# Hybrid trunk layers: gated linear recurrence, short convolution, adaptive norms, gated FFN

A Trainium2 kernel in raw Bass, and a series of changes to it. Each change is traced through the code, then its result is given.

The kernel runs L layers over 576 token columns held in X, with each engine looping over l in its own block. Weights stream in pairs of 128-column tiles: the SP queue fills RAW[:, s], the scalar engine's split rounds it into WH, and the vector engine's split writes the remainder into WL. The PE sums three products (WH with high and low inputs, WL with high inputs) per k chunk, in two PSUM banks per tile. The semaphores raw_full, hi_done, lo_done and tile_done form the ring that reuses the two weight slots, and psum_free releases the PSUM slots. Norms pass from squares and a PE statistic through rstd to normalise and norm_round, which hand the chunks of NH and NL to the PE by norm_ready, while the WORK buffer is shared by many views in turn.

## The inputs

The reference program's inputs, by name, type and shape:

~~~text
x_prompt: float32 [1, 512, 1024]
x_sample: float32 [8, 8, 1024]
c_prompt: float32 [1, 1024]
c_sample: float32 [8, 1024]
state_lru_h: float32 [2, 8, 512]
state_lru_conv: float32 [2, 8, 3, 512]
state_sc_conv: float32 [2, 8, 2, 512]
state_ffn_conv: float32 [2, 8, 2, 2816]
w_ada: float32 [2, 1024, 6144]
b_ada: float32 [2, 6144]
norm1_g: float32 [2, 1024]
norm2_g: float32 [2, 1024]
w_in: float32 [2, 1024, 2560]
lru_conv_w: float32 [2, 4, 512]
lru_conv_b: float32 [2, 512]
lru_wa: float32 [2, 8, 64, 64]
lru_ba: float32 [2, 512]
lru_wx: float32 [2, 8, 64, 64]
lru_bx: float32 [2, 512]
lru_lambda: float32 [2, 512]
sc_conv_w: float32 [2, 3, 512]
w_out: float32 [2, 1024, 1024]
ffn_w_up: float32 [2, 1024, 5632]
ffn_conv_w: float32 [2, 3, 2816]
ffn_w_down: float32 [2, 2816, 1024]
final_g: float32 [1024]
~~~

## The kernel

This version passes the check below. Parts that the changes do not touch are left out, as marked.

~~~python
from contextlib import ExitStack
import concourse.bass as bass
from concourse import mybir
F32 = mybir.dt.float32
F32R = mybir.dt.float32r
ALU = mybir.AluOpType
ACT = mybir.ActivationFunctionType
P = 128
EPS = 1e-6
RG_C = 8.0
def hybrid_trunk_kernel(nc, a, o):
    L, D = a["w_ada"].shape[:2]
    SEQ = a["x_prompt"].shape[1]
    NB, TS = a["x_sample"].shape[:2]
    DH = a["lru_lambda"].shape[1]
    DFF = a["ffn_conv_w"].shape[2]
    HD = a["lru_wa"].shape[2]
    KX, KH, KF = D // P, DH // P, DFF // P
    HALF = (SEQ + NB * TS) // 2
    HP, HB = SEQ // 2, NB // 2
    HS = HALF - HP
    TOK = 2 * HALF
    PADS = 3
    SB0, SW = PADS + SEQ, PADS + TS
    PADW = SB0 + NB * SW
    NJ = 1 + NB
    GROUPS = [8, 8, KF - 16]
    NST_ = NB * TS
    assert (KX, KH, KF, HALF, NJ) == (8, 4, 22, 288, 9)
    V_BADA, V_N1, V_N2, V_CW, V_CB, V_BA, V_BX, V_LAM, V_SW = 0, 48, 56, 64, 80, 84, 88, 92, 96
    V_FW, V_SH, V_SLC, V_SSC, V_SF, V_SP, V_NSP, VN = 108, 174, 206, 302, 366, 718, 722, 726
    VT = [(0, 108, 4, 0), (1, 98, 4, 108), (2, 96, 4, 206), (3, 64, 4, 302),
          (4, 128, 5, 0), (5, 128, 5, 128), (6, 96, 5, 256)]
    N_LCS, N_SCS, N_HS, N_LCP, N_SCP, N_HP, N_FP, N_FS, NN = 0, 96, 160, 192, 204, 212, 216, 260, 612
    NST = [(0, 96), (96, 96), (192, 68), (260, 128), (388, 128), (516, 96)]
    NSO = [("lru_conv_s", 0, 0, 96, 0), ("sc_conv_s", 1, 0, 64, 0), ("lru_h_s", 1, 64, 32, 0),
# ... lines 37 to 39 left out
    T_CS, T_HS, T_BS, T_GL, T_WOUT = 4, 8, 12, 16, 20
    T_UP, T_DN = [28, 52, 76], [44, 68, 88]
    TL, PL = 96, 48
    MOD_SH1, MOD_G1, MOD_SH2, MOD_SC2, MOD_G2 = 0, 16, 24, 32, 40
    MOD_SC1 = 8
    with ExitStack() as ctx:
        def sb(name, shape, dt=F32):
            return ctx.enter_context(nc.sbuf_tensor(name, shape, dt))
        def sem(name):
            return ctx.enter_context(nc.semaphore(name))
        X = sb("X", [P, KX, 2, HALF])
        NH = sb("norm_hi", [P, KX, 2, HALF], F32R)
        NL = sb("norm_lo", [P, KX, 2, HALF], F32R)
        MH = sb("mid_hi", [P, 8, 2, HALF], F32R)
        ML = sb("mid_lo", [P, 8, 2, HALF], F32R)
        RAW = sb("w_raw", [P, 2, 8, 256])
        WH = sb("w_hi", [P, 2, 8, 256], F32R)
        WL = sb("w_lo", [P, 2, 8, 256], F32R)
        AW = sb("ada_w", [P, 2048])
        CT = sb("silu_c", [P, KX, 32])
        VEC = sb("vec", [P, L, VN])
        CUR = sb("vec_now", [P, VN])
        MOD = sb("mod", [P, 6 * KX, NJ])
        GS = sb("gain", [P, KX, NJ])
        BNEXT = sb("bias_next", [P, 16])
        ADS = sb("ada_rows", [P, 512])
        BLK = sb("gate_w", [P, 2, KH, P])
        IDN = sb("ident", [P, P])
        ONE = sb("ones", [P, P])
        AVG = sb("avg", [P, 1])
        EPST = sb("eps", [P, 1])
        STD = sb("std", [P, 6])
        RST = sb("rstd", [P, 6])
        FG = sb("final_gain", [P, KX])
        NS = sb("new_states", [P, NN])
        SMALL = sb("small", [P, 160])
        XTMP = sb("x_tmp", [P, 2, NST_])
        WORK = sb("work", [P, 15 * PADW])
        def wk(i):
            return WORK[:, i * PADW:(i + 1) * PADW]
        CIN = [wk(0), wk(1)]
        XC = [wk(2 + c) for c in range(KH)]
        Z = [wk(6 + c) for c in range(KH)]
        TR, TI, TT = wk(10), wk(11), wk(12)
        HID = [wk(13), wk(14)]
        UC, GE = [wk(2), wk(3)], [wk(4), wk(5)]
        ACC = wk(14)[:, 0:TOK]
        SQ = [wk(11)[:, 0:TOK], wk(12)[:, 0:TOK]]
        SQ0 = [NS[:, 0:TOK], CUR[:, 0:TOK]]
        RSS = wk(4)[:, 0:TOK]
        T1 = [wk(3)[:, 0:TOK], wk(5)[:, 0:TOK]]
        DIAG = WORK[:, 13 * PADW:13 * PADW + 6 * P].rearrange("p (i n) -> p i n", i=6)
        NSR = WORK[:, 7 * PADW:7 * PADW + 6 * P].rearrange("p (i n) -> p i n", i=6)
        XROW = WORK[:, 0:6 * D].rearrange("p (a n) -> p a n", a=6)
        VROW = WORK[:, 6 * D:6 * D + 15 * P].rearrange("p (a n) -> p a n", a=15)
        RAWF = [RAW[:, i].rearrange("p k n -> p (k n)") for i in range(2)]
        EARLY = [(AW[:], None), (RAWF[0], None), (RAWF[1], None), (WORK[:, 0:2048], None), (WORK[:, 2048:4096], None),
                 (WORK[:, 4096:6144], None), (AW[:], 0), (WORK[:, 0:2048], 3)]
        YROW = [RAW[:, i // 2].rearrange("p k n -> p (k n)")[:, (i % 2) * D:(i % 2 + 1) * D] for i in range(4)] \
            + [AW[:, 0:D], AW[:, D:2 * D]]
        PS = ctx.enter_context(nc.psum_tensor("ps", [P, 8, 512], F32))
        B_R, B_I, B_MISC, B_ADA = 4, 5, 6, 7
        def halves(t):
            return t[:, 0:TOK].rearrange("p (h n) -> p h n", h=2)
        def pr(t3):
            return t3[:, :, 0:HP]
        def sm(t3):
            return t3[:, :, HP:HALF].rearrange("p h (b t) -> p h b t", t=TS)
        def pp(t):
            return t[:, PADS:SB0].rearrange("p (h n) -> p h n", h=2)
        def spad(t):
            return t[:, SB0:PADW].rearrange("p (b n) -> p b n", b=NB)
        def sp4(t):
            return t[:, SB0:PADW].rearrange("p (h b n) -> p h b n", h=2, b=HB)[:, :, :, PADS:SW]
        def slot(s):
            return PS[:, 2 * s:2 * s + 2, 0:HALF]
        def perseq(v):
            return v.rearrange("p (h b u) -> p h b u", h=2, u=1).broadcast_to([P, 2, HB, TS])
        def token_tiles():
            return [(i, i // 2, (i % 2) * P, P) if i < 4 else (i, i - 4, HP, HS) for i in range(6)]
# ... lines 120 to 141 left out
        NVEC = 16 * L
        block = ctx.enter_context(nc.Block())
        def done(l, t):
            return l * TL + t + 5
        def read(l, t):
            return l * (TL // 2) + t // 2 + 2
# ... lines 148 to 165 left out
            def load(p, s, src):
                src = src.rearrange("o (k p) c -> p (o k) c", p=P)
                sp.wait_ge(lo_done, p + 1)
                sp.dma_start(RAW[:, s, 0:src.shape[1], :], src).then_inc(raw_full[s], 16)
# ... lines 170 to 205 left out
            def ada_load(n, l, r, k):
                chunk = l * KX + k
                pool.wait_ge(ada_slices, n + 1)
                pool.dma_start(AW[:], a["w_ada"].rearrange("l (k p) c -> (l k) p c", p=P)
                               [bass.ds(chunk, 1), :, r * 2048:(r + 1) * 2048]
                               .rearrange("o p c -> p (o c)")).then_inc(ada_w_full, 16)
# ... lines 212 to 223 left out
        def _(pe):
            T = nc.tensor
# ... lines 226 to 228 left out
            def chunk(i, s, k, xh, xl, start, stop):
                r, c = i // 2, (i % 2) * P
                for h in range(2):
                    out = PS[:, 2 * s + h, 0:HALF]
                    T.matmul(out, WH[:, r, k, c:c + P], xh[:, k, h, :], start=start, stop=False)
                    T.matmul(out, WH[:, r, k, c:c + P], xl[:, k, h, :], start=False, stop=False)
                    last = T.matmul(out, WL[:, r, k, c:c + P], xh[:, k, h, :], start=False, stop=stop)
                return last
            def tile(pair, i, xh, xl, order, ready=None):
                if i % 2 == 0:
                    pe.wait_ge(lo_done, pair + (i // 2 + 3))
                pe.wait_ge(psum_free[i % 2], pair + (i // 2 + 1))
                for j, k in enumerate(order):
                    if ready is not None:
                        pe.wait_ge(ready[0], ready[1] + (j + 1))
                    last = chunk(i, i % 2, k, xh, xl, j == 0, j == len(order) - 1)
                last.then_inc(tile_done, 1)
            def first_quad(pair, ready, rs):
                for k in range(KX):
                    pe.wait_ge(norm_ready, ready + (k + 1))
                    for i in range(4):
                        if k == 0:
                            if i % 2 == 0:
                                pe.wait_ge(lo_done, pair + (i // 2 + 3))
                            if i < 2:
                                pe.wait_ge(psum_free[i], pair + 1)
                            if i == 3:
                                pe.wait_ge(rs_copied, rs)
                        last = chunk(i, i, k, NH, NL, k == 0, k == KX - 1)
                        if k == KX - 1:
                            last.then_inc(tile_done, 1)
            def ada_slice(n, k):
                src = EARLY[k][0] if n is None else AW
                if n is None:
                    pe.wait_ge(early_full[k], 16)
                else:
                    pe.wait_ge(ada_w_full, (n - KX) * 16 + 16)
                for g in range(4):
                    last = T.matmul(PS[32 * g:32 * g + 32, B_ADA, :], CT[:, k, :], src[:, g * 512:(g + 1) * 512],
                                    start=(k == 0), stop=(k == KX - 1))
                last.then_inc(ada_slices, 1)
            def ada_turn(m):
                pe.wait_ge(ada_rows_ready, m)
                for q in range(4):
                    last = T.transpose(PS[:, B_MISC, q * P:(q + 1) * P], ADS[:, q * P:(q + 1) * P], IDN[:])
                last.then_inc(ada_cols_done, 1)
            def norm_stats(m):
                pe.wait_ge(acc_ready, m)
                for i, h, t0, w in token_tiles():
                    last = T.matmul(PS[0:w, B_ADA, i:i + 1], ACC[:, h * HALF + t0:h * HALF + t0 + w], AVG[:],
                                    start=True, stop=True)
                last.then_inc(stat_done, 1)
            def norm_spread(m):
                pe.wait_ge(diag_ready, m)
                for i, h, t0, w in token_tiles():
                    last = T.matmul(PS[:, 6 + h, t0:t0 + w], ONE[0:w, :], DIAG[0:w, i, 0:w], start=True, stop=True)
                last.then_inc(rs_done, 1)
# ... lines 286 to 291 left out
                    pe.wait_ge(x_ready, k - 1)
                for i, h, t0, w in token_tiles():
                    last = T.transpose(PS[:, 2 * (k % 2) + h, t0:t0 + w], XROW[0:w, i, k * P:(k + 1) * P], IDN[0:w, 0:w])
                last.then_inc(x_cols, 1)
            norm_stats(1)
            pe.wait_ge(c_ready, 1)
            pe.wait_ge(std_ready, 1)
            for k in range(KX):
                ada_slice(None, k)
                if k == 3:
                    pe.wait_ge(v_in, 16 * NVEC)
                    for l in range(L):
                        if l:
# ... lines 305 to 308 left out
            ada_turn(1)
            pe.wait_ge(mod_ready, 1)
            norm_spread(1)
            with pe.Fori(0, L) as l:
                first_quad(l * PL, l * 16, l * 2 + 1)
                for t in range(4, T_UP[0]):
# ... lines 315 to 317 left out
                        tile(l * PL + t // 4 * 2, t % 4, MH, ML, [4, 5, 6, 7, 0, 1, 2, 3],
                             (mid_ready, l * 30) if t == T_WOUT else None)
                    if t in (12, 20):
                        if t == 12:
                            pe.wait_ge(gate_read, l * 8 + 4)
                        ada_turn(l * 3 + (2 if t == 12 else 3))
                    i, k = (t - 4) // 8, (t - 4) % 8
                    if t == 4:
                        pe.wait_ge(psum_free[1], l * PL + 3)
                    if k == 0:
                        pe.wait_ge(ada_rows_ready, l * 3 + (i + 1))
                    ada_slice(l * 24 + (8 + 8 * i + k), k)
                    if t in (9, 11, 13, 15):
                        c = (t - 9) // 2
                        pe.wait_ge(xc_ready, l * 4 + (c + 1))
                        if c == 0:
                            pe.wait_ge(blk_full, l * 64 + 64)
                        else:
                            if c == 2:
                                pe.wait_ge(mod_ready, l * 3 + 2)
                            pe.wait_ge(gate_read, l * 8 + 2 * c)
                        for m, b in ((0, B_R), (1, B_I)):
                            T.matmul(PS[:, b, :], BLK[:, m, c, :], XC[c][:, PADS:SB0], start=True, stop=True)
                            T.matmul(PS[:, B_MISC, m * NST_:(m + 1) * NST_], BLK[:, m, c, :],
                                     spad(XC[c])[:, :, PADS:SW], start=True, stop=True).then_inc(gate_done, 1)
                pe.wait_ge(ada_rows_ready, l * 3 + 4)
                norm_stats(l * 2 + 2)
                pe.wait_ge(mod_ready, l * 3 + 3)
                norm_spread(l * 2 + 2)
                first_quad(l * PL + T_UP[0] // 2, l * 16 + 8, l * 2 + 2)
                made = 8
                for g, K in enumerate(GROUPS):
# ... lines 350 to 358 left out
                    if g == 2:
                        pe.wait_ge(ns_ready, l + 1)
                        pe.wait_ge(mod_ready, l * 3 + 4)
                        for i, (c0, n) in enumerate(NST):
# ... lines 363 to 381 left out
        def _(act):
            A = nc.scalar.activation
            act.sem_inc(ns_out, 16)
            for l in range(L):
                def rows(name):
                    return a[name][l].rearrange("(k p) -> k p", p=P)
# ... lines 388 to 400 left out
            def split(l, n, q=0):
                s = n % 2
                act.wait_ge(raw_full[s], l * (8 * PL) + q * 16 + 16 * (n // 2 + 1))
                act.wait_ge(tile_done, l * TL + q * 4 + (2 * n + 2))
                A(WH[:, s], RAW[:, s], ACT.Copy).then_inc(hi_done, 1)
            def ada_rows(m, first=False):
                act.wait_ge(ada_slices, m * 8 + 1)
                if not first:
                    act.wait_ge(ada_cols_done, m - 1)
                A(ADS[:], PS[:, B_ADA, :], ACT.Copy).then_inc(ada_rows_ready, 1)
            def std(m):
                act.wait_ge(stat_done, m)
                A(STD[:, 0:4], PS[:, B_ADA, 0:4], ACT.Sqrt, bias=EPST[:])
                A(STD[0:HS, 4:6], PS[0:HS, B_ADA, 4:6], ACT.Sqrt, bias=EPST[0:HS, :]).then_inc(std_ready, 1)
            def square(n, m, sq=SQ):
                act.wait_ge(x_ready, n + (m + 1))
                A(halves(sq[m % 2]), X[:, m], ACT.Square).then_inc(sq_ready, 1)
            def norm_round(m, n, sh):
                act.wait_ge(t1_ready, n + 1)
                A(halves(RSS), PS[:, 6:8, 0:HALF], ACT.Copy).then_inc(rs_copied, 1)
                for k in range(KX):
                    act.wait_ge(t1_ready, n + (k + 1))
                    A(pr(NH[:, k]), pr(halves(T1[k % 2])), ACT.Identity, scale=GS[:, k, 0:1], bias=MOD[:, sh + k, 0:1])
                    act.wait_ge(norm_f, n + (k + 1))
                    A(NH[:, k, :, HP:HALF], halves(HID[k % 2])[:, :, HP:HALF], ACT.Copy).then_inc(norm_hi, 1)
            act.wait_ge(c_cols, 1)
            A(SMALL[:, 0:72], PS[:, B_MISC, 0:72], ACT.Sigmoid).then_inc(c_sig, 1)
            for k in range(KX):
                square(0, k, SQ0)
            std(1)
            for l in range(L):
                act.wait_ge(v_cols, l + 1)
                A(VEC[:, l, 0:366], PS[:, 4, 0:366], ACT.Copy).then_inc(v_ready, 1)
                A(VEC[:, l, 366:718], PS[:, 5, 0:352], ACT.Copy).then_inc(v_ready, 1)
            act.wait_ge(v_ready, 2 * L)
            for l in range(L):
                A(SMALL[:, 80 + 4 * l:84 + 4 * l], VEC[:, l, V_LAM:V_LAM + 4], ACT.Abs).then_inc(act_step, 1)
            act.wait_ge(act_step, L)
            A(SMALL[:, 88:96], SMALL[:, 80:88], ACT.Exp, scale=-1.0).then_inc(lam_e, 1)
            ada_rows(1, first=True)
            with act.Fori(0, L) as l:
                split(l, 0)
                norm_round(l * 2 + 1, l * 16, MOD_SH1)
                split(l, 1)
                for c in range(KH):
                    act.wait_ge(tile_done, done(l, c))
                    if c >= 2:
                        act.wait_ge(xc_ready, l * 4 + (c - 1))
                    A(pp(CIN[c % 2]), pr(slot(c)), ACT.Copy)
                    A(sp4(CIN[c % 2]), sm(slot(c)), ACT.Copy).then_inc(psum_free[c % 2], 1)
                    if c == 1:
                        split(l, 2)
                split(l, 3)
                act.wait_ge(ns_out, l * (16 * len(NSO)) + 16)
                for c in range(KH):
                    act.wait_ge(tile_done, done(l, T_CS + c))
                    A(pp(Z[c]), pr(slot(c % 2)), ACT.Copy)
                    A(sp4(Z[c]), sm(slot(c % 2)), ACT.Copy).then_inc(psum_free[c % 2], 1)
                    if c == 1:
                        split(l, 4)
                split(l, 5)
                def gates(c):
# ... lines 463 to 471 left out
                    A(TT[:, PADS:], TR[:, PADS:], ACT.Tanh, scale=CUR[:, V_SP + c:V_SP + c + 1])
                    A(TR[:, PADS:], TR[:, PADS:], ACT.Exp, scale=CUR[:, V_NSP + c:V_NSP + c + 1]).then_inc(lru_act, 1)
                    act.wait_ge(m2_ready, l * 4 + (c + 1))
                    A(TT[:, PADS:], TT[:, PADS:], ACT.Sqrt).then_inc(lru_act, 1)
                def sc_round(c):
                    act.wait_ge(psum_free[c % 2], read(l, T_BS + c))
                    A(MH[:, 4 + c], halves(HID[c % 2]), ACT.Copy).then_inc(prod_hi, 1)
# ... lines 479 to 491 left out
                for c in range(KH):
                    act.wait_ge(tile_done, done(l, T_GL + c))
                    if c >= 2:
                        act.wait_ge(lru_prod, l * 4 + (c - 1))
                    A(CIN[c % 2][:, PADS:PADS + TOK].rearrange("p (h n) -> p h n", h=2), slot(c % 2),
                      ACT.Gelu_apprx_tanh).then_inc(psum_free[c % 2], 1)
                    if c == 1:
                        split(l, 10)
                    act.wait_ge(lru_prod, l * 4 + (c + 1))
                    A(MH[:, c], halves(HID[c % 2]), ACT.Copy).then_inc(prod_hi, 1)
                ada_rows(l * 3 + 3)
                split(l, 11)
                act.preload_act_table(ACT.Sqrt)
                for m in range(KX):
                    if m == 7:
                        ada_rows(l * 3 + 4)
                    square(l * 16 + 8, m)
                    if m in (1, 3, 5):
                        split(l, 12 + m // 2)
                std(l * 2 + 2)
                norm_round(l * 2 + 2, l * 16 + 8, MOD_SH2)
                made = 0
                for g, K in enumerate(GROUPS):
                    act.preload_act_table(ACT.Gelu_apprx_tanh)
                    with act.Fori(0, K // 2) as q:
                        split(l, T_UP[g] // 2 + 1, q)
                        for e in range(2):
                            act.wait_ge(tile_done, l * TL + q * 4 + (T_UP[g] + e + 5))
                            A(pp(CIN[e]), pr(slot(e)), ACT.Copy)
                            A(sp4(CIN[e]), sm(slot(e)), ACT.Copy).then_inc(psum_free[e], 1)
                        split(l, T_UP[g] // 2 + 2, q)
                        for e in range(2):
                            act.wait_ge(conv_out, l * KF + q * 2 + (made + e + 1))
                            A(GE[e][:, PADS:], UC[e][:, PADS:], ACT.Gelu_apprx_tanh).then_inc(gelu_out, 1)
                        for e in range(2):
                            act.wait_ge(psum_free[e], l * PL + q * 2 + (T_UP[g] // 2 + 3))
                            A(MH[:, bass.ds(q * 2 + e, 1)].rearrange("p o h n -> p (o h) n"), halves(HID[e]), ACT.Copy)\
                                .then_inc(prod_hi, 1)
                    nd = T_DN[g] // 2
                    split(l, nd + 1)
                    if g < 2:
                        for n in range(nd + 2, nd + 5):
                            split(l, n)
                    else:
                        act.preload_act_table(ACT.Sqrt)
                        for m in range(KX):
# ... lines 538 to 540 left out
                            if m == 4:
                                act.wait_ge(ns_rows, l + 1)
                                for i, (c0, n) in enumerate(NST):
                                    A(NSR[0:n, i, :], PS[0:n, B_MISC if i < 4 else B_R, (i % 4) * P:(i % 4 + 1) * P],
                                      ACT.Copy).then_inc(ns_read, 1)
                        std(l * 2 + 3)
                        act.wait_ge(ns_read, l * 6 + 6)
# ... lines 548 to 562 left out
        def _(dve):
            V = nc.vector
            class Steps:
                base, n = 0, 0
                def __call__(self, ins):
                    ins.then_inc(dve_step, 1)
                    self.n += 1
                    dve.wait_ge(dve_step, self.base + self.n)
# ... lines 571 to 574 left out
            def split(l, n, q=0):
                s = n % 2
                dve.wait_ge(hi_done, l * PL + q * 2 + (n + 1))
                V.tensor_tensor(WL[:, s], RAW[:, s], WH[:, s].bitcast(F32), ALU.subtract).then_inc(lo_done, 1)
            def low(dst_lo, src, hi, signal):
                V.tensor_tensor(dst_lo, src, hi.bitcast(F32), ALU.subtract).then_inc(signal, 1)
            def product(row, g2, g4, src, signal):
                V.tensor_tensor(pr(halves(row)), g2, pr(src), ALU.mult)
                V.tensor_tensor(sm(halves(row)), g4, sm(src), ALU.mult).then_inc(signal, 1)
            def modulation(m, c0, bias):
                dve.wait_ge(ada_cols_done, m)
                out = MOD[:, c0:c0 + 16, :].rearrange("p (g q) j -> p g q j", g=4)
                src = PS[:, B_MISC, :].rearrange("p (q g j) -> p g q j", q=4, g=4)[:, :, :, 0:NJ]
                b = bias.rearrange("p (g q u) -> p g q u", g=4, u=1).broadcast_to([P, 4, 4, NJ])
                V.tensor_tensor(out, src, b, ALU.add).then_inc(mod_ready, 1)
            def gains(c0, v):
                step(V.tensor_scalar(GS[:], MOD[:, c0:c0 + KX, :], 1.0, None, ALU.add))
                g = CUR[:, v:v + KX].rearrange("p (k u) -> p k u", u=1).broadcast_to([P, KX, NJ])
                step(V.tensor_tensor(GS[:], GS[:], g, ALU.mult))
            def sum_square(n, m, sq=SQ):
                dve.wait_ge(sq_ready, n + (m + 1))
                if m == 0:
                    ins = V.tensor_copy(ACC, sq[0])
                else:
                    ins = V.tensor_tensor(ACC, ACC, sq[m % 2], ALU.add)
                if m < KX - 1:
                    step(ins)
                else:
                    ins.then_inc(acc_ready, 1)
            def rstd(m):
                dve.wait_ge(std_ready, m)
                step(V.reciprocal(RST[:], STD[:]))
                V.tensor_tensor(DIAG, IDN[:].rearrange("p (u n) -> p u n", u=1).broadcast_to([P, 6, P]),
                                RST[:].rearrange("p (i u) -> p i u", u=1).broadcast_to([P, 6, P]),
                                ALU.mult).then_inc(diag_ready, 1)
            def normalise(m, n, sh):
                def scaled(k):
                    rs = PS[:, 6:8, 0:HALF] if k == 0 else halves(RSS)
                    V.tensor_tensor(halves(T1[k % 2]), X[:, k], rs, ALU.mult).then_inc(t1_ready, 1)
                    dve.wait_ge(t1_ready, n + (k + 1))
                dve.wait_ge(rs_done, m)
                scaled(0)
                for k in range(KX):
                    f, t = halves(HID[k % 2]), halves(T1[k % 2])
                    V.tensor_tensor(sm(f), sm(t), perseq(GS[:, k, 1:NJ]), ALU.mult)
                    step(V.tensor_scalar(pr(f), pr(t), GS[:, k, 0:1], MOD[:, sh + k, 0:1], ALU.mult, ALU.add))
                    V.tensor_tensor(sm(f), sm(f), perseq(MOD[:, sh + k, 1:NJ]), ALU.add).then_inc(norm_f, 1)
                    if 0 < k < KX - 1:
                        scaled(k + 1)
                    dve.wait_ge(norm_hi, n + (k + 1))
                    low(NL[:, k], halves(HID[k % 2]), NH[:, k], norm_ready)
                    if k == 0:
                        dve.wait_ge(rs_copied, m)
                        scaled(1)
            def residual(wait, s, xm, mod, free, signal=None):
                dve.wait_ge(tile_done, wait)
                V.scalar_tensor_tensor(out=pr(xm), in0=pr(slot(s)), scalar=mod(0, 1), in1=pr(xm),
                                       op0=ALU.mult, op1=ALU.add)
                tmp = XTMP[:, s].rearrange("p (h b t) -> p h b t", h=2, t=TS)
                V.tensor_tensor(tmp, sm(slot(s)), perseq(mod(1, NJ)), ALU.mult).then_inc(psum_free[s], 1)
                dve.wait_ge(psum_free[s], free)
                ins = V.tensor_tensor(sm(xm), sm(xm), tmp, ALU.add)
                if signal is None:
                    step(ins)
                else:
                    ins.then_inc(signal, 1)
            def conv3(out, row, w):
                step(V.tensor_scalar(out[:, PADS:], row[:, PADS:], w(2), None, ALU.mult))
                for k in range(2):
                    ins = V.scalar_tensor_tensor(out=out[:, PADS:], in0=row[:, k + 1:PADW - 2 + k], scalar=w(k),
                                                 in1=out[:, PADS:], op0=ALU.mult, op1=ALU.add)
                    if k == 0:
                        step(ins)
                return ins
# ... lines 649 to 653 left out
                                 SMALL[:, 8:72].rearrange("p (b k) -> p k b", k=KX), ALU.mult))
            V.tensor_copy(FG[:], PS[:, B_MISC, 72:80]).then_inc(c_ready, 1)
            for k in range(KX):
                dve.wait_ge(x_cols, k + 1)
                V.tensor_copy(X[:, k], slot(k % 2)).then_inc(x_ready, 1)
                if k:
                    sum_square(0, k - 1, SQ0)
            sum_square(0, KX - 1, SQ0)
            dve.wait_ge(lam_e, 1)
            rstd(1)
            E, Zs, Z2, Q, M0 = (SMALL[:, c:c + 8] for c in (88, 96, 104, 112, 120))
            step(V.tensor_scalar(Q, E, 2.0, None, ALU.add))
            step(V.reciprocal(Q, Q))
            step(V.tensor_tensor(Zs, E, Q, ALU.mult))
            step(V.tensor_tensor(Z2, Zs, Zs, ALU.mult))
            step(V.tensor_scalar(Q, Z2, 1.0 / 17, None, ALU.mult))
# ... lines 670 to 683 left out
                step(V.memset(spad(row)[:, :, 0:PADS], 0.0))
            before = step.n
            with dve.Fori(0, L) as l:
                step.base, step.n = l * DVE_STEPS + before, 0
                after = l * -1 + (L - 1)
                step(V.tensor_copy(CUR[:], VEC[:, bass.ds(l, 1), :].rearrange("p o n -> p (o n)")))
                dve.wait_ge(mod_ready, l * 3 + 1)
                gains(MOD_SC1, V_N1)
                split(l, 0)
                normalise(l * 2 + 1, l * 16, MOD_SH1)
                split(l, 1)
                slc = CUR[:, V_SLC:V_SLC + 96].rearrange("p (b k c) -> p b k c", k=3, c=KH)
                nlcs = NS[:, N_LCS:N_LCS + 96].rearrange("p (b k c) -> p b k c", k=3, c=KH)
                nlcp = NS[:, N_LCP:N_LCP + 12].rearrange("p (k c) -> p k c", c=KH)
                for c in range(KH):
                    row, s = CIN[c % 2], c % 2
                    step(V.tensor_copy(spad(row)[:, :, 0:3], slc[:, :, :, c]))
                    dve.wait_ge(psum_free[s], read(l, c))
                    V.tensor_copy(nlcp[:, :, c], row[:, SB0 - 3:SB0])
                    V.tensor_copy(nlcs[:, :, :, c], spad(row)[:, :, SW - 3:SW])
# ... lines 704 to 706 left out
                    for k in range(3):
                        ins = V.scalar_tensor_tensor(out=out, in0=row[:, k:PADW - 3 + k], scalar=cw[k], in1=out,
                                                     op0=ALU.mult, op1=ALU.add)
                        if k < 2:
                            step(ins)
                    ins.then_inc(xc_ready, 1)
                    if c == 1:
                        split(l, 2)
# ... lines 715 to 722 left out
                def c_times_h(c):
                    s = c % 2
                    dve.wait_ge(psum_free[s], read(l, T_CS + c))
                    dve.wait_ge(tile_done, done(l, T_HS + c))
                    V.tensor_tensor(pp(Z[c]), pp(Z[c]), pr(slot(s)), ALU.mult)
                    V.tensor_tensor(sp4(Z[c]), sp4(Z[c]), sm(slot(s)), ALU.mult).then_inc(psum_free[s], 1)
                    dve.wait_ge(psum_free[s], read(l, T_HS + c))
                    V.tensor_copy(NS[:, N_SCP:N_SCP + 8].rearrange("p (k c) -> p k c", c=KH)[:, :, c], Z[c][:, SB0 - 2:SB0])
                    V.tensor_copy(NS[:, N_SCS:N_SCS + 64].rearrange("p (b k c) -> p b k c", k=2, c=KH)[:, :, :, c],
                                  spad(Z[c])[:, :, SW - 2:SW])
                def lru_m2(c):
                    dve.wait_ge(lru_act, l * 8 + (2 * c + 1))
                    step(V.tensor_tensor(CIN[1][:, PADS:], TR[:, PADS:], TR[:, PADS:], ALU.mult))
                    V.scalar_tensor_tensor(out=TT[:, PADS:], in0=CIN[1][:, PADS:], scalar=1.0, in1=TT[:, PADS:],
                                           op0=ALU.add, op1=ALU.mult).then_inc(m2_ready, 1)
                    step(V.tensor_tensor(TI[:, PADS:], TI[:, PADS:], XC[c][:, PADS:], ALU.mult))
# ... lines 739 to 751 left out
                def short_conv(c):
                    s = c % 2
                    step(conv3(CIN[0], Z[c], lambda k: CUR[:, V_SW + 4 * k + c:V_SW + 4 * k + c + 1]))
                    dve.wait_ge(tile_done, done(l, T_BS + c))
                    product(HID[s], pp(CIN[0]), sp4(CIN[0]), slot(s), psum_free[s])
                    dve.wait_ge(prod_hi, l * 30 + (c + 1))
                    low(ML[:, 4 + c], halves(HID[s]), MH[:, 4 + c], mid_ready)
# ... lines 759 to 779 left out
                for c in range(KH):
                    s = c % 2
                    dve.wait_ge(psum_free[s], read(l, T_GL + c))
                    gl = CIN[s][:, PADS:PADS + TOK].rearrange("p (h n) -> p h n", h=2)
                    product(HID[s], pp(XC[c]), sp4(XC[c]), gl, lru_prod)
                    if c == 1:
                        split(l, 10)
                    dve.wait_ge(prod_hi, l * 30 + (c + 5))
                    low(ML[:, c], halves(HID[s]), MH[:, c], mid_ready)
                split(l, 11)
                for m in range(KX):
                    residual(done(l, T_WOUT + m), m % 2, X[:, m], lambda a_, b_, m=m: MOD[:, MOD_G1 + m, a_:b_],
                             read(l, T_WOUT + m), x_ready)
                    if m == 0:
                        modulation(l * 3 + 3, 32, CUR[:, 32:48])
                        dve.wait_ge(mod_ready, l * 3 + 3)
                        gains(MOD_SC2, V_N2)
                    else:
                        sum_square(l * 16 + 8, m - 1)
                    if m in (1, 3, 5):
                        split(l, 12 + m // 2)
                sum_square(l * 16 + 8, KX - 1)
                step(V.tensor_copy(BNEXT[:], VEC[:, bass.ds(after, 1), 0:16].rearrange("p o n -> p (o n)")))
                rstd(l * 2 + 2)
                normalise(l * 2 + 2, l * 16 + 8, MOD_SH2)
                ssf = CUR[:, V_SF:V_SF + 352].rearrange("p (b k m) -> p b k m", k=2, m=KF)
                nfs = NS[:, N_FS:N_FS + 352].rearrange("p (b k m) -> p b k m", k=2, m=KF)
                nfp = NS[:, N_FP:N_FP + 44].rearrange("p (k m) -> p k m", m=KF)
                def up_quad(g, q, made, v_slot):
                    split(l, T_UP[g] // 2 + 1, q)
                    for e in range(2):
                        row = CIN[e]
                        ch = bass.ds(q * 2 + (made + e), 1)
                        step(V.tensor_copy(spad(row)[:, :, 1:3], ssf[:, :, :, ch].rearrange("p b k o -> p b (k o)")))
                        dve.wait_ge(psum_free[e], l * PL + q * 2 + (T_UP[g] // 2 + 2))
                        V.tensor_copy(nfp[:, :, ch].rearrange("p k o -> p (k o)"), row[:, SB0 - 2:SB0])
                        V.tensor_copy(nfs[:, :, :, ch].rearrange("p b k o -> p b (k o)"), spad(row)[:, :, SW - 2:SW])
                        conv3(UC[e], row, lambda k: CUR[:, bass.ds(q * 2 + (V_FW + KF * k + made + e), 1)])\
                            .then_inc(conv_out, 1)
                    split(l, T_UP[g] // 2 + 2, q)
                    for e in range(2):
                        dve.wait_ge(tile_done, l * TL + q * 4 + (T_UP[g] + 2 + e + 5))
                        dve.wait_ge(gelu_out, l * KF + q * 2 + (made + e + 1))
                        product(HID[e], pp(GE[e]), sp4(GE[e]), slot(v_slot + e), psum_free[e])
                        dve.wait_ge(prod_hi, l * 30 + q * 2 + (8 + made + e + 1))
                        mid = bass.ds(q * 2 + e, 1)
                        low(ML[:, mid].rearrange("p o h n -> p (o h) n"), halves(HID[e]),
                            MH[:, mid].rearrange("p o h n -> p (o h) n"), mid_ready)
                made = 0
                for g, K in enumerate(GROUPS):
# ... lines 830 to 852 left out
                                         .rearrange("p o j -> p (o j)"),
                                         l * PL + q * 2 + (T_DN[g] // 2 + e // 2 + 2))
                            assert step.n == 4
                        step.base, step.n = base, at + 8
                    else:
                        V.tensor_copy(XTMP[:, 0, 0:1], NS[:, 0:1]).then_inc(ns_ready, 1)
                        dve.wait_ge(ns_ready, l + 1)
                        split(l, nd + 1)
                        for m in range(KX):
                            residual(done(l, T_DN[g] + m), m % 2, X[:, m], lambda a_, b_, m=m: MOD[:, MOD_G2 + m, a_:b_],
                                     read(l, T_DN[g] + m), x_ready)
                            if m:
                                sum_square(l * 16 + 16, m - 1)
# ... lines 866 to 880 left out
UP_STEPS = 6
DVE_STEPS = 180
_OUT = ["y_prompt", "y_sample", "new_lru_h_p", "new_lru_conv_p", "new_sc_conv_p", "new_ffn_conv_p",
        "new_lru_h_s", "new_lru_conv_s", "new_sc_conv_s", "new_ffn_conv_s"]
_INS = ["x_prompt", "x_sample", "c_prompt", "c_sample", "state_lru_h", "state_lru_conv", "state_sc_conv",
# ... lines 886 to 888 left out
def kernel(**inputs):
# ... lines 890 to 894 left out
    for name in _INS:
        arrays["in_" + name] = x = np.ascontiguousarray(inputs[name])
        a[name] = nc.dram_tensor("in_" + name, x.shape, mybir.dt.from_np(x.dtype), kind="ExternalInput").ap()
    L, DB, _, DH = inputs["state_lru_conv"].shape
    DFF = inputs["state_ffn_conv"].shape[3]
# ... lines 900 to 902 left out
    for name, shape in zip(_OUT, shapes):
        o[name] = nc.dram_tensor("out_" + name, tuple(shape), F32, kind="ExternalOutput").ap()
# ... lines 905 to 908 left out
~~~

## The check

Each version is built for the chip and then run in the instruction-level simulator with its race detector on. The run must end, and the outputs must be finite and agree with the reference within bounds. A version can fail by a data race (a PSUM bank conflict among them), a semaphore race, a deadlock, NaN or inf, wrong values, a read of memory that it has not written, or a refusal by the build. The simulator fills memory that was never written with NaN and refuses most reads of bytes that still belong to an earlier tile.

## Change 1, to the kernel above

~~~diff
--- before.py
+++ after.py
@@ -85,7 +85,6 @@
         UC, GE = [wk(2), wk(3)], [wk(4), wk(5)]
         ACC = wk(14)[:, 0:TOK]
         SQ = [wk(11)[:, 0:TOK], wk(12)[:, 0:TOK]]
-        SQ0 = [NS[:, 0:TOK], CUR[:, 0:TOK]]
         RSS = wk(4)[:, 0:TOK]
         T1 = [wk(3)[:, 0:TOK], wk(5)[:, 0:TOK]]
         DIAG = WORK[:, 13 * PADW:13 * PADW + 6 * P].rearrange("p (i n) -> p i n", i=6)
@@ -262,7 +261,7 @@
                 if n is None:
                     pe.wait_ge(early_full[k], 16)
                 else:
-                    pe.wait_ge(ada_w_full, (n - KX) * 16 + 16)
+                    pe.wait_ge(ada_w_full, n * 16 + 16)
                 for g in range(4):
                     last = T.matmul(PS[32 * g:32 * g + 32, B_ADA, :], CT[:, k, :], src[:, g * 512:(g + 1) * 512],
                                     start=(k == 0), stop=(k == KX - 1))
@@ -295,7 +294,6 @@
                 last.then_inc(x_cols, 1)
             norm_stats(1)
             pe.wait_ge(c_ready, 1)
-            pe.wait_ge(std_ready, 1)
             for k in range(KX):
                 ada_slice(None, k)
                 if k == 3:
@@ -321,12 +319,13 @@
                         if t == 12:
                             pe.wait_ge(gate_read, l * 8 + 4)
                         ada_turn(l * 3 + (2 if t == 12 else 3))
-                    i, k = (t - 4) // 8, (t - 4) % 8
-                    if t == 4:
-                        pe.wait_ge(psum_free[1], l * PL + 3)
-                    if k == 0:
-                        pe.wait_ge(ada_rows_ready, l * 3 + (i + 1))
-                    ada_slice(l * 24 + (8 + 8 * i + k), k)
+                    if True:
+                        i, k = (t - 4) // 8, (t - 4) % 8
+                        if t == 4:
+                            pe.wait_ge(psum_free[1], l * PL + 3)
+                        if k == 0:
+                            pe.wait_ge(ada_rows_ready, l * 3 + (i + 1))
+                        ada_slice(l * 24 + (8 + 8 * i + k), k)
                     if t in (9, 11, 13, 15):
                         c = (t - 9) // 2
                         pe.wait_ge(xc_ready, l * 4 + (c + 1))
@@ -412,9 +411,9 @@
                 act.wait_ge(stat_done, m)
                 A(STD[:, 0:4], PS[:, B_ADA, 0:4], ACT.Sqrt, bias=EPST[:])
                 A(STD[0:HS, 4:6], PS[0:HS, B_ADA, 4:6], ACT.Sqrt, bias=EPST[0:HS, :]).then_inc(std_ready, 1)
-            def square(n, m, sq=SQ):
+            def square(n, m):
                 act.wait_ge(x_ready, n + (m + 1))
-                A(halves(sq[m % 2]), X[:, m], ACT.Square).then_inc(sq_ready, 1)
+                A(halves(SQ[m % 2]), X[:, m], ACT.Square).then_inc(sq_ready, 1)
             def norm_round(m, n, sh):
                 act.wait_ge(t1_ready, n + 1)
                 A(halves(RSS), PS[:, 6:8, 0:HALF], ACT.Copy).then_inc(rs_copied, 1)
@@ -426,7 +425,7 @@
             act.wait_ge(c_cols, 1)
             A(SMALL[:, 0:72], PS[:, B_MISC, 0:72], ACT.Sigmoid).then_inc(c_sig, 1)
             for k in range(KX):
-                square(0, k, SQ0)
+                square(0, k)
             std(1)
             for l in range(L):
                 act.wait_ge(v_cols, l + 1)
@@ -587,16 +586,17 @@
                 src = PS[:, B_MISC, :].rearrange("p (q g j) -> p g q j", q=4, g=4)[:, :, :, 0:NJ]
                 b = bias.rearrange("p (g q u) -> p g q u", g=4, u=1).broadcast_to([P, 4, 4, NJ])
                 V.tensor_tensor(out, src, b, ALU.add).then_inc(mod_ready, 1)
+                dve.wait_ge(mod_ready, m)
             def gains(c0, v):
                 step(V.tensor_scalar(GS[:], MOD[:, c0:c0 + KX, :], 1.0, None, ALU.add))
                 g = CUR[:, v:v + KX].rearrange("p (k u) -> p k u", u=1).broadcast_to([P, KX, NJ])
                 step(V.tensor_tensor(GS[:], GS[:], g, ALU.mult))
-            def sum_square(n, m, sq=SQ):
+            def sum_square(n, m):
                 dve.wait_ge(sq_ready, n + (m + 1))
                 if m == 0:
-                    ins = V.tensor_copy(ACC, sq[0])
+                    ins = V.tensor_copy(ACC, SQ[0])
                 else:
-                    ins = V.tensor_tensor(ACC, ACC, sq[m % 2], ALU.add)
+                    ins = V.tensor_tensor(ACC, ACC, SQ[m % 2], ALU.add)
                 if m < KX - 1:
                     step(ins)
                 else:
@@ -616,9 +616,9 @@
                 scaled(0)
                 for k in range(KX):
                     f, t = halves(HID[k % 2]), halves(T1[k % 2])
-                    V.tensor_tensor(sm(f), sm(t), perseq(GS[:, k, 1:NJ]), ALU.mult)
-                    step(V.tensor_scalar(pr(f), pr(t), GS[:, k, 0:1], MOD[:, sh + k, 0:1], ALU.mult, ALU.add))
+                    step(V.tensor_tensor(sm(f), sm(t), perseq(GS[:, k, 1:NJ]), ALU.mult))
                     V.tensor_tensor(sm(f), sm(f), perseq(MOD[:, sh + k, 1:NJ]), ALU.add).then_inc(norm_f, 1)
+                    V.tensor_scalar(pr(f), pr(t), GS[:, k, 0:1], MOD[:, sh + k, 0:1], ALU.mult, ALU.add)
                     if 0 < k < KX - 1:
                         scaled(k + 1)
                     dve.wait_ge(norm_hi, n + (k + 1))
@@ -657,10 +657,10 @@
                 dve.wait_ge(x_cols, k + 1)
                 V.tensor_copy(X[:, k], slot(k % 2)).then_inc(x_ready, 1)
                 if k:
-                    sum_square(0, k - 1, SQ0)
-            sum_square(0, KX - 1, SQ0)
+                    sum_square(0, k - 1)
+            sum_square(0, KX - 1)
+            rstd(1)
             dve.wait_ge(lam_e, 1)
-            rstd(1)
             E, Zs, Z2, Q, M0 = (SMALL[:, c:c + 8] for c in (88, 96, 104, 112, 120))
             step(V.tensor_scalar(Q, E, 2.0, None, ALU.add))
             step(V.reciprocal(Q, Q))
@@ -687,7 +687,6 @@
                 step.base, step.n = l * DVE_STEPS + before, 0
                 after = l * -1 + (L - 1)
                 step(V.tensor_copy(CUR[:], VEC[:, bass.ds(l, 1), :].rearrange("p o n -> p (o n)")))
-                dve.wait_ge(mod_ready, l * 3 + 1)
                 gains(MOD_SC1, V_N1)
                 split(l, 0)
                 normalise(l * 2 + 1, l * 16, MOD_SH1)
@@ -792,7 +791,6 @@
                              read(l, T_WOUT + m), x_ready)
                     if m == 0:
                         modulation(l * 3 + 3, 32, CUR[:, 32:48])
-                        dve.wait_ge(mod_ready, l * 3 + 3)
                         gains(MOD_SC2, V_N2)
                     else:
                         sum_square(l * 16 + 8, m - 1)
@@ -856,7 +854,6 @@
                         step.base, step.n = base, at + 8
                     else:
                         V.tensor_copy(XTMP[:, 0, 0:1], NS[:, 0:1]).then_inc(ns_ready, 1)
-                        dve.wait_ge(ns_ready, l + 1)
                         split(l, nd + 1)
                         for m in range(KX):
                             residual(done(l, T_DN[g] + m), m % 2, X[:, m], lambda a_, b_, m=m: MOD[:, MOD_G2 + m, a_:b_],
~~~

The change drops SQ0 so the opening squares use SQ, raises the ada_w_full count in ada_slice, removes or moves several waits, among them std_ready on the PE, and reorders the arithmetic in normalise. Two things are to be checked: whether wk(11) and wk(12) hold nothing still needed from VROW when square writes them, and whether each ada_w_full value awaited is reached by the ada_load calls allowed before it.

`T.matmul(PS[:, b, :], BLK[:, m, c, :], XC[c][:, PADS:SB0]` fills a 512-column bank, so SEQ is 512, TS is 8 and PADW is 603. VROW takes WORK columns 6144 to 8063. wk(11) and wk(12) run from 11 * 603 up to 13 * 603 = 7839, inside it. VROW's DMAs into these columns are counted on v_in, and the PE awaits them with `pe.wait_ge(v_in, 16 * NVEC)` at `k == 3`, after norm_stats(1). norm_stats(1) waits for acc_ready, which needs all eight opening squares. square waits only on x_ready, raised by the copies into X. So square(0, 0) writes WORK bytes while nothing orders it after the DMA writes to the same bytes, and the PE has yet to read them.

Slice n = 8, the first in the loop, now waits for 8 * 16 + 16 = 144, nine loads, where the kernel above waits for 16. Every ada_load refills the one AW, so no second load may land before slice 8 has read the first. That wait is never met, but it lies in the layer loop, and the racing squares come before it.

Verdict: it fails with a data race.

Result: the version failed with a data race.

~~~text
RaceCondition: Single-core race (core 0)
WRITE(work) without proper synchronization with prior op WRITE(work) that updates v_in to 208, but this WRITE only waited on v_in >= 0. The prior op is SDMA packets on HWDGE queue of Activation (qActDynamicHW) engines 0,1,2,3,4,5,6,7,8,9,10,11,12,13,14,15 (#12 on engine 0).
Prior Instruction I-4297 : ACT DMACopy out=[dt.float32@work_set+6528:[[9045, 64], [1, 128]]] in=[dt.float32@in_state_sc_conv_set:[[128, 64], [1, 128]]] queue=qActDynamicHW mode=Copy oob_is_err=True cce_op=AluOpType.bypass single_packet=False ant_dge_precooked=False  update:S[v_in]+=16
Current Instruction I-4320 : ACT Activation wait:S[x_ready]>=1 out=[dt.float32@work_set+6633:[[9045, 128], [1, 576]]] in=[dt.float32@X_set:[[4608, 128], [1, 576]], 0, 1, 0] func=ActivationFunctionType.Square  update:S[sq_ready]++1
~~~

## Change 2, to the kernel above

~~~diff
--- before.py
+++ after.py
@@ -244,9 +244,12 @@
                     last = chunk(i, i % 2, k, xh, xl, j == 0, j == len(order) - 1)
                 last.then_inc(tile_done, 1)
             def first_quad(pair, ready, rs):
-                for k in range(KX):
-                    pe.wait_ge(norm_ready, ready + (k + 1))
-                    for i in range(4):
+                half = KX // 2
+                for k, tiles in [(k, range(4)) for k in range(half)] + \
+                        [(k, t) for t in ((0, 1), (2, 3)) for k in range(half, KX)]:
+                    if 0 in tiles:
+                        pe.wait_ge(norm_ready, ready + (k + 1))
+                    for i in tiles:
                         if k == 0:
                             if i % 2 == 0:
                                 pe.wait_ge(lo_done, pair + (i // 2 + 3))
~~~

The change reorders first_quad so that all four tiles take the first half of the k chunks together, and then tiles 0 and 1 take the second half before tiles 2 and 3. Two things are to be checked: whether every read of NH and NL follows a norm_ready wait covering its k, and whether tile_done still rises in the order on which split relies to reuse WH and WL.

The new list runs k = 0 to 3 with all four tiles, then k = 4 to 7 with (0, 1), then k = 4 to 7 with (2, 3). The wait is taken whenever 0 is in tiles, so ready + 1 to ready + 8 have all been awaited before the last pass. norm_ready is raised by low, which writes NL[:, k] after `dve.wait_ge(norm_hi, n + (k + 1))`, so each count covers NH and NL of its k. The last pass reads k = 4 to 7, which ready + 8 covers.

tile_done rises at `k == KX - 1`: tiles 0 and 1 in the second pass, 2 and 3 in the third. done puts tile 0 at count 5, so split(l, 2) waits for tiles 0 and 1 (count 6) and split(l, 3) for tiles 2 and 3 (count 8). The last pass reads only r = 1, so slot 0 is free at 6. The Trainium skill's page "TensorE: Matmul & The Clock Gate" states that matmuls complete in program order, so each count means finished reads. Each tile keeps its own banks and ascending k.

Verdict: it passes the check.

Result: the version passed the check.

## Change 3, to the kernel above

~~~diff
--- before.py
+++ after.py
@@ -426,7 +426,7 @@
             act.wait_ge(c_cols, 1)
             A(SMALL[:, 0:72], PS[:, B_MISC, 0:72], ACT.Sigmoid).then_inc(c_sig, 1)
             for k in range(KX):
-                square(0, k, SQ0)
+                square(0, k)
             std(1)
             for l in range(L):
                 act.wait_ge(v_cols, l + 1)
~~~

The change makes the scalar engine's opening square calls write to the default SQ buffers, while the vector engine's sum_square calls are left as they were. Two things are to be checked: whether sum_square(0, ...) reads the buffers into which square(0, k) has written, and whether wk(11) and wk(12) are free of live VROW data when the opening squares are written.

square(0, k) now takes the default, so `A(halves(sq[m % 2]), X[:, m], ACT.Square)` writes wk(11) and wk(12) and raises sq_ready. The vector engine still calls `sum_square(0, k - 1, SQ0)`. At m = 0 that waits for sq_ready at 1 and issues `V.tensor_copy(ACC, sq[0])`, where sq[0] is NS[:, 0:TOK], 576 columns. The writes that sq_ready announces no longer go to NS. The printed vector-engine copies into NS, through nlcp, nlcs, nfp, nfs and c_times_h, belong to the body of `dve.Fori(0, L)`, which follows this sum. The wait is therefore satisfied by a write to another buffer, and the first sum copies NS bytes that have never been written.

PADW is 603, so wk(11) and wk(12) lie at columns 11 * 603 to 7838, inside VROW's 6144 to 8063. square has no v_in wait, and the PE takes VROW's rows in these columns only after norm_stats(1), so the overlap is a second fault, one of ordering between accesses that can each execute. The unwritten read is enough to stop the run: under every timing, the first sum itself makes it.

Verdict: it reads memory that it has not written, or goes out of bounds.

Result: the version read memory that it had not written, or went out of bounds.

~~~text
RuntimeError: Attempt to read data for sbuf tensor new_states (id: 30) accessed memory that's uninitialized
~~~

## Change 4, to the kernel above

~~~diff
--- before.py
+++ after.py
@@ -440,8 +440,8 @@
             ada_rows(1, first=True)
             with act.Fori(0, L) as l:
                 split(l, 0)
+                split(l, 1)
                 norm_round(l * 2 + 1, l * 16, MOD_SH1)
-                split(l, 1)
                 for c in range(KH):
                     act.wait_ge(tile_done, done(l, c))
                     if c >= 2:
@@ -509,24 +509,32 @@
                     if m in (1, 3, 5):
                         split(l, 12 + m // 2)
                 std(l * 2 + 2)
+                act.preload_act_table(ACT.Gelu_apprx_tanh)
+                split(l, T_UP[0] // 2 + 1)
                 norm_round(l * 2 + 2, l * 16 + 8, MOD_SH2)
+                def up_quad(g, q, made, v_slot):
+                    if v_slot == 0:
+                        split(l, T_UP[g] // 2 + 1, q)
+                    for e in range(2):
+                        act.wait_ge(tile_done, l * TL + q * 4 + (T_UP[g] + e + 5))
+                        A(pp(CIN[e]), pr(slot(e)), ACT.Copy)
+                        A(sp4(CIN[e]), sm(slot(e)), ACT.Copy).then_inc(psum_free[e], 1)
+                    split(l, T_UP[g] // 2 + 2, q)
+                    for e in range(2):
+                        act.wait_ge(conv_out, l * KF + q * 2 + (made + e + 1))
+                        A(GE[e][:, PADS:], UC[e][:, PADS:], ACT.Gelu_apprx_tanh).then_inc(gelu_out, 1)
+                    for e in range(2):
+                        act.wait_ge(psum_free[e], l * PL + q * 2 + (T_UP[g] // 2 + 3))
+                        A(MH[:, bass.ds(q * 2 + e, 1)].rearrange("p o h n -> p (o h) n"), halves(HID[e]), ACT.Copy)\
+                            .then_inc(prod_hi, 1)
                 made = 0
                 for g, K in enumerate(GROUPS):
-                    act.preload_act_table(ACT.Gelu_apprx_tanh)
-                    with act.Fori(0, K // 2) as q:
-                        split(l, T_UP[g] // 2 + 1, q)
-                        for e in range(2):
-                            act.wait_ge(tile_done, l * TL + q * 4 + (T_UP[g] + e + 5))
-                            A(pp(CIN[e]), pr(slot(e)), ACT.Copy)
-                            A(sp4(CIN[e]), sm(slot(e)), ACT.Copy).then_inc(psum_free[e], 1)
-                        split(l, T_UP[g] // 2 + 2, q)
-                        for e in range(2):
-                            act.wait_ge(conv_out, l * KF + q * 2 + (made + e + 1))
-                            A(GE[e][:, PADS:], UC[e][:, PADS:], ACT.Gelu_apprx_tanh).then_inc(gelu_out, 1)
-                        for e in range(2):
-                            act.wait_ge(psum_free[e], l * PL + q * 2 + (T_UP[g] // 2 + 3))
-                            A(MH[:, bass.ds(q * 2 + e, 1)].rearrange("p o h n -> p (o h) n"), halves(HID[e]), ACT.Copy)\
-                                .then_inc(prod_hi, 1)
+                    if g:
+                        act.preload_act_table(ACT.Gelu_apprx_tanh)
+                    else:
+                        up_quad(0, 0, 0, 2)
+                    with act.Fori(1 if g == 0 else 0, K // 2) as q:
+                        up_quad(g, q, made, 0)
                     nd = T_DN[g] // 2
                     split(l, nd + 1)
                     if g < 2:
~~~

The change moves two scalar-engine split calls ahead of norm_round, preloads the Gelu table earlier, and peels the first up_quad of group 0 out of its loop. Two things are to be checked: whether the raw_full and tile_done counts awaited by the early splits are reachable before norm_round runs, and whether the peeled up_quad and Fori(1, ...) together keep every split and semaphore count as before.

split(l, 1) waits for raw_full[1] at 384l + 16 and tile_done at 96l + 4. done(l, 0) is 96l + 5, so the second count precedes this layer's first tile. The load of pair 48l + 1 needs lo_done at 48l + 2, below the 48l + 3 that first_quad awaits for this layer's first pair. split(l, 15) waits for 96l + 32 = done(l, 27), already behind the residual that square m = 7 awaited. Its load needs lo_done at 48l + 16, which pair 13 supplies when the vector engine splits it at m = 3. None of these counts needs norm_round.

Group 0 had four trips, splitting pairs 15 + 2q and 16 + 2q. Now 15 comes early, up_quad(0, 0, 0, 2) skips it and splits 16, and q = 1 to 3 split 17 to 22. hi_done rises once per pair in the same order, and each quad keeps two increments of gelu_out and prod_hi. Between the preload and the first Gelu stand only Copy and Identity, which the Trainium skill's page "ScalarE: Activation LUTs" places in every table set.

Verdict: it passes the check.

Result: the version passed the check.

## Change 5, on top of change 4

~~~diff
--- before.py
+++ after.py
@@ -244,9 +244,12 @@
                     last = chunk(i, i % 2, k, xh, xl, j == 0, j == len(order) - 1)
                 last.then_inc(tile_done, 1)
             def first_quad(pair, ready, rs):
-                for k in range(KX):
-                    pe.wait_ge(norm_ready, ready + (k + 1))
-                    for i in range(4):
+                half = KX // 2
+                for k, tiles in [(k, range(4)) for k in range(half)] + \
+                        [(k, t) for t in ((0, 1), (2, 3)) for k in range(half, KX)]:
+                    if 0 in tiles:
+                        pe.wait_ge(norm_ready, ready + (k + 1))
+                    for i in tiles:
                         if k == 0:
                             if i % 2 == 0:
                                 pe.wait_ge(lo_done, pair + (i // 2 + 3))
~~~

The change reorders first_quad so that tiles 0 and 1 finish the second half of the k chunks before tiles 2 and 3 begin it. Two things are to be checked: whether the early scalar-engine split writes WH[:, 1] only after its previous readers have finished, and whether the norm_ready waits taken with tiles 0 and 1 cover the later NH and NL reads of tiles 2 and 3.

split(l, 1) waits for tile_done at 96l + 4. done(l - 1, 95) equals 96l + 4, so for later layers tiles 94 and 95, the last readers of WH[:, 1], have finished; in layer 0 that count precedes tile 0. split(l, 15) waits for 96l + 32 = done(l, 27), which covers tiles 26 and 27 of pair 13. Those readers come from tile(), outside first_quad. The next rewrites, pairs 3 and 17, wait for 96l + 8 and 96l + 36, tiles 3 and 31. first_quad raises tile_done for 0 and 1, then 2 and 3, each at `k == KX - 1`. Matmuls complete in program order by the Trainium skill's page "TensorE: Matmul & The Clock Gate", so slot 1 is released only after the (2, 3) pass.

The waits taken while 0 is in tiles reach ready + 8 before tiles 2 and 3 resume at k = 4. low raises norm_ready only after awaiting norm_hi for the same k and writing NL[:, k]. ready + 8 therefore covers every NH and NL chunk that the last pass reads.

Verdict: it passes the check.

Result: the version passed the check.

## Change 6, on top of change 4

~~~diff
--- before.py
+++ after.py
@@ -698,8 +698,8 @@
                 dve.wait_ge(mod_ready, l * 3 + 1)
                 gains(MOD_SC1, V_N1)
                 split(l, 0)
+                split(l, 1)
                 normalise(l * 2 + 1, l * 16, MOD_SH1)
-                split(l, 1)
                 slc = CUR[:, V_SLC:V_SLC + 96].rearrange("p (b k c) -> p b k c", k=3, c=KH)
                 nlcs = NS[:, N_LCS:N_LCS + 96].rearrange("p (b k c) -> p b k c", k=3, c=KH)
                 nlcp = NS[:, N_LCP:N_LCP + 12].rearrange("p (k c) -> p k c", c=KH)
@@ -809,12 +809,14 @@
                 sum_square(l * 16 + 8, KX - 1)
                 step(V.tensor_copy(BNEXT[:], VEC[:, bass.ds(after, 1), 0:16].rearrange("p o n -> p (o n)")))
                 rstd(l * 2 + 2)
+                split(l, T_UP[0] // 2 + 1)
                 normalise(l * 2 + 2, l * 16 + 8, MOD_SH2)
                 ssf = CUR[:, V_SF:V_SF + 352].rearrange("p (b k m) -> p b k m", k=2, m=KF)
                 nfs = NS[:, N_FS:N_FS + 352].rearrange("p (b k m) -> p b k m", k=2, m=KF)
                 nfp = NS[:, N_FP:N_FP + 44].rearrange("p (k m) -> p k m", m=KF)
                 def up_quad(g, q, made, v_slot):
-                    split(l, T_UP[g] // 2 + 1, q)
+                    if v_slot == 0:
+                        split(l, T_UP[g] // 2 + 1, q)
                     for e in range(2):
                         row = CIN[e]
                         ch = bass.ds(q * 2 + (made + e), 1)
~~~

The change moves two vector-engine split calls ahead of normalise and makes up_quad split its first weight pair only when v_slot is 0. Two things are to be checked: whether the hi_done counts awaited by the early splits are reached without progress in normalise, and whether each weight pair is still split exactly once, so that lo_done matches what load, tile and first_quad await.

In the version it starts from, the scalar engine runs split(l, 0) and split(l, 1) before norm_round, and split(l, 15) between std(l * 2 + 2) and the second norm_round. The vector engine's early splits await hi_done at 48l + 2 and 48l + 16, which those calls raise. Their loads need lo_done at 48l + 2 and 48l + 16; tile counts pair 0 at 3, so these mean the preceding layer's pair 47 (in layer 0, no pair) and this layer's pair 13, both already split. std(l * 2 + 2), which raises the std_ready that rstd awaits, also precedes split(l, 15). Nothing in normalise is needed, so neither engine waits in a circle.

first_quad puts tiles 2 and 3 in PSUM slots 2 and 3, while tile() uses `i % 2`. product reads `slot(v_slot + e)`, so v_slot is 2 for group 0's first quad and 0 for all others. That quad skips pair 15, already split, and still splits 16; the others split both their pairs. lo_done thus rises once per pair in ascending order, so load, tile and first_quad meet the pair they count. split calls no step, so the step counts stand.

Verdict: it passes the check.

Result: the version passed the check.

## Change 7, on top of change 5

~~~diff
--- before.py
+++ after.py
@@ -701,8 +701,8 @@
                 dve.wait_ge(mod_ready, l * 3 + 1)
                 gains(MOD_SC1, V_N1)
                 split(l, 0)
+                split(l, 1)
                 normalise(l * 2 + 1, l * 16, MOD_SH1)
-                split(l, 1)
                 slc = CUR[:, V_SLC:V_SLC + 96].rearrange("p (b k c) -> p b k c", k=3, c=KH)
                 nlcs = NS[:, N_LCS:N_LCS + 96].rearrange("p (b k c) -> p b k c", k=3, c=KH)
                 nlcp = NS[:, N_LCP:N_LCP + 12].rearrange("p (k c) -> p k c", c=KH)
@@ -812,6 +812,7 @@
                 sum_square(l * 16 + 8, KX - 1)
                 step(V.tensor_copy(BNEXT[:], VEC[:, bass.ds(after, 1), 0:16].rearrange("p o n -> p (o n)")))
                 rstd(l * 2 + 2)
+                split(l, T_UP[0] // 2 + 1)
                 normalise(l * 2 + 2, l * 16 + 8, MOD_SH2)
                 ssf = CUR[:, V_SF:V_SF + 352].rearrange("p (b k m) -> p b k m", k=2, m=KF)
                 nfs = NS[:, N_FS:N_FS + 352].rearrange("p (b k m) -> p b k m", k=2, m=KF)
~~~

The change moves the vector engine's split(l, 1) ahead of normalise and adds a split at T_UP[0] // 2 + 1 before the second normalise, leaving up_quad as it was. Two things are to be checked: whether the hi_done counts awaited by these early splits are reached before norm_round runs, and whether lo_done rises once per weight pair, as load, tile and first_quad count it.

The scalar engine of the version it starts from runs split(l, 1) and split(l, 15) before the matching norm_round. They raise hi_done to 48l + 2 and 48l + 16, the counts that the vector engine's early splits await. Both are reached without normalise.

up_quad still opens with `split(l, T_UP[g] // 2 + 1, q)`. With T_UP[0] = 28 and q = 0 that is pair 15 again, so the vector engine splits it twice. In layer 0, first_quad's count of 3 for pair 0 puts lo_done at 18 after the first split of pair 15. load for pair 17 waits `lo_done, p + 1` = 18, so SP may now overwrite RAW[:, 1]. After normalise the second split reads RAW[:, 1] on `hi_done` at 16 alone. That count rests on the scalar engine's wait for raw_full[1] at 16 * 8 = 128, pair 15's load; pair 17's load takes it to 144. Nothing orders the read against that DMA write.

lo_done also runs one ahead from here, releasing later loads and tiles early, but those counts follow from this second split, whose read comes first.

Verdict: it fails with a data race.

Result: the version failed with a data race.

~~~text
RaceCondition: Single-core race (core 0)
READ(w_raw) without proper synchronization with prior op WRITE(w_raw) that updates raw_full1 to 144, but this READ only waited on raw_full1 >= 128. The prior op is SDMA packets on HWDGE queue of SP (qSPDynamicHW) engines 0,1,2,3,4,5,6,7,8,9,10,11,12,13,14,15 (#31 on engine 0).
Prior Instruction I-219 :  SP DMACopy out=[dt.float32@w_raw_set+2048:[[4096, 128], [256, 8], [1, 256]], R64[SP_bcreg0_lo:SP_bcreg0_hi]] in=[dt.float32@in_ffn_w_up_set:R[SP_tmp_217][[5632, 128], [720896, 8], [1, 256]], R64[SP_bcreg0_lo:SP_bcreg0_hi]] queue=qSPDynamicHW mode=Copy oob_is_err=True cce_op=AluOpType.bypass single_packet=False ant_dge_precooked=True  update:S[raw_full1]+=16
[cut]
~~~
